# A change to a kernel

A Trainium2 kernel in raw Bass. Each change is traced through the code before it is run; then its result is given, and at the end why.

## The inputs

From the reference program:

~~~python
D_MODEL = 1024
BATCH = 1
SEQ = 1024
DEPTH = 1
D_MIX = D_MODEL
GROUP_WIDTH = D_MIX // 4
BLOCK_Q = 128
SB_HEADS = 4
SB_HEAD_DIM = GROUP_WIDTH // SB_HEADS
DA_HEADS = 4
DA_V_DIM = GROUP_WIDTH // DA_HEADS
DA_QK_DIM = DA_V_DIM // 2
DA_SUBLN_EPS = 1e-5
CONV_WIDTH = 3
RW_HEADS = 4
RW_HEAD_DIM = GROUP_WIDTH // RW_HEADS
RW_DECAY_RANK = 32
RW_A_RANK = 32
RW_GATE_RANK = 64
RW_LN_EPS = 64e-5
REL_BUCKETS = 32
REL_MAX_DIST = 128
N_EXPERTS = 16
N_EXPERT_GROUPS = 4
EXPERTS_PER_GROUP = N_EXPERTS // N_EXPERT_GROUPS
TOP_K = 2
D_EXPERT = 256
LN_EPS = 1e-5
DEEPNORM_ALPHA = (2 * DEPTH) ** 0.25
DEEPNORM_BETA = (8 * DEPTH) ** -0.25
SB_COLS = 3 * GROUP_WIDTH
DA_COLS = 3 * GROUP_WIDTH
SC_COLS = 3 * GROUP_WIDTH
RW_COLS = 3 * GROUP_WIDTH + RW_DECAY_RANK + RW_A_RANK + RW_GATE_RANK
P_IN = SB_COLS + DA_COLS + SC_COLS + RW_COLS
IN_SPLITS = [SB_COLS, SB_COLS + DA_COLS, SB_COLS + DA_COLS + SC_COLS]
kernel_name = 'hybrid_parallel_groups_grouped_moe'
~~~

The reference program's inputs, by name, type and shape:

~~~text
x: float32 [1, 1024, 1024]
w_in: float32 [1, 1024, 3200]
w_out: float32 [1, 1024, 1024]
da_lambda: float32 [1, 4, 32]
da_subln: float32 [1, 64]
sc_conv: float32 [1, 3, 256]
rw_mu: float32 [1, 896]
rw_vecs: float32 [1, 7, 256]
rw_w_up: float32 [1, 32, 256]
rw_a_up: float32 [1, 32, 256]
rw_g_up: float32 [1, 64, 256]
ln_gain: float32 [1, 2, 1024]
ln_bias: float32 [1, 2, 1024]
rel_bias: float32 [32, 4]
router_w: float32 [1024, 16]
router_b: float32 [16]
moe_w_in: float32 [1, 16, 1024, 512]
moe_w_down: float32 [1, 16, 256, 1024]
~~~

## The kernel

This version passes the check below. Parts that the changes do not touch are left out, as marked.

~~~python
import math
from contextlib import ExitStack, nullcontext
import numpy as np
import concourse.bass as bass
from concourse import mybir
F32 = mybir.dt.float32
I32 = mybir.dt.int32
ALU = mybir.AluOpType
ACT = mybir.ActivationFunctionType
AX = mybir.AxisListType
D, T, P = 1024, 1024, 128
KD = D // P
NT = T // P
GW = 256
HD = 64
RW_COLS = 3 * GW + 128
P_IN = 9 * GW + RW_COLS
NE, FE = 16, 256
EPG = 4
ALPHA = 2 ** 0.25
LAM_INIT = 0.8 - 0.6
DECAY = math.exp(-0.5)
NEG = -1e30
BLOCKS = NE + (2 * T - NE) // P
NBP = 32
SB0, DA0, SC0, RW0 = 0, 3 * GW, 6 * GW, 9 * GW
BUCKETS, MAX_DIST = 32, 128
LT5 = 3 * P
RW_SHARE = 3.0
IDENT, SU, UI, SL, ONES, BO, BM, M1, M1T, MB, NEGD, SCANM, NCST = 0, 1, 2, 3, 4, 5, 6, 7, 8, 9, 15, 16, 17
def constants():
    r = np.arange(P)
    row, col = r[:, None], r[None, :]
    c = np.zeros((P, NCST, P), np.float32)
    c[:, IDENT] = row == col
    c[:, SU] = row < col
    c[:, UI] = row <= col
    c[:, SL] = row > col
    c[:, ONES] = 1
    c[:, BO] = row // HD == col // HD
    c[:, BM] = (row // HD == col // HD) / HD
    def level(b):
        return (row // (2 * b) == col // (2 * b)) & (row // b % 2 == 1) & (col // b % 2 == 0)
    c[:, M1] = level(1)
    c[:, M1T] = level(1).T
    for n in range(6):
        c[:, MB + n] = level(2 << n)
    c[:, NEGD] = np.where(row > col, 0.0, NEG)
    c[:, SCANM] = np.broadcast_to(col != 0, (P, P))
    d = 2 * P - 1 - np.arange(LT5)
    n = np.maximum(d, 0)
    nf = np.maximum(n, 1).astype(np.float32)
    big = 16 + (np.log(nf / np.float32(16)) / np.float32(math.log(MAX_DIST / 16)) * np.float32(16)).astype(np.int32)
    bucket = np.where(n < 16, n, np.minimum(big, BUCKETS - 1))
    hot = np.zeros((BUCKETS + 1, LT5), np.float32)
    hot[bucket[d >= 0], np.nonzero(d >= 0)[0]] = 1
    hot[BUCKETS, d < 0] = NEG
    s = np.zeros((P, 64), np.float32)
    s[:, 0:NBP] = np.arange(NBP)
    s[0:32, 32] = -2.0
    s[32:, 32] = -1.0
    s[:, 33], s[:, 34], s[:, 35] = 64e-5, 1e-5, 1.0
    tok = (np.arange(NT)[None, :] * P + r[:, None]).astype(np.int32)
    return {"c_mats": c.reshape(P, NCST * P), "c_hot": hot, "c_small": s, "c_tok": tok}
def layer_kernel(nc, x, w_in, w_out, da_lambda, da_subln, sc_conv, rw_mu, rw_vecs, rw_w_up, rw_a_up, rw_g_up,
                 ln_gain, ln_bias, rel_bias, router_w, router_b, moe_w_in, moe_w_down,
                 c_mats, c_hot, c_small, c_tok, out):
    ctx = ExitStack()
    with ctx:
        ctx.enter_context(nc.allow_non_contiguous_dma("small parameter columns"))
        def sb(name, shape, dt=F32):
            return ctx.enter_context(nc.sbuf_tensor(name, shape, dt))
        def sem(name):
            return ctx.enter_context(nc.semaphore(name))
        bias_d = nc.dram_tensor("bias_d", [4, P * LT5], F32)
        x1_d = nc.dram_tensor("x1_d", [T, D], F32)
        y_d = nc.dram_tensor("y_d", [BLOCKS * P, D], F32)
        slot_d = nc.dram_tensor("slot_d", [NBP * P, 1], I32)
        cst = sb("cst", [P, NCST, P])
        small = sb("small", [P, 64])
        tok = sb("tok", [P, NT], I32)
        mu = sb("mu", [P, 7])
        vecs = sb("vecs", [P, 7, 2])
        conv = sb("conv", [P, 3, 2])
        subg = sb("subg", [P, 1])
        relb = sb("relb", [BUCKETS, 4])
        lp = sb("lp", [P, 4, 32])
        lam = sb("lam", [P, 8])
        low_up = sb("low_up", [P, GW])
        rwr = sb("rwr", [P, KD, NE])
        rbias = sb("rbias", [P, NE])
        dfac = sb("dfac", [P, 2, NT])
        smid = sb("smid", [P, 2, NT])
        stat = sb("stat", [P, 64])
        mixT = sb("mixT", [P, 8, T])
        qk = sb("qk", [P, 8, T])
        vt = sb("vt", [P, NT, 2 * GW])
        mid = sb("mid", [P, 6 * T + 7 * (T + 1)])
        sc = mid[:, 0:6 * T].rearrange("p (j t) -> p j t", j=6)
        rw = mid[:, 6 * T:].rearrange("p (j t) -> p j t", j=7)
        arena = sb("arena", [P, 16 * 1024])
        def region(at, *dims):
            n = 1
            for d in dims:
                n *= d
            v = arena[:, at:at + n]
            if len(dims) == 2:
                return v.rearrange("p (a b) -> p a b", a=dims[0])
            if len(dims) == 3:
                return v.rearrange("p (a b c) -> p a b c", a=dims[0], b=dims[1])
            return v
        def C(i):
            return cst[:, i, :]
        pz = [ctx.enter_context(nc.psum_tensor(f"pz{i}", [P, 1024], F32)) for i in range(2)]
        pb = [ctx.enter_context(nc.psum_tensor(f"pb{i}", [P, 512], F32)) for i in range(4)]
        bank = [pz[0][:, 0:512], pz[0][:, 512:1024], pz[1][:, 0:512], pz[1][:, 512:1024]] + [b[:, :] for b in pb]
        names = """kk_scale ln_done rw_rstd da_rstd mats_in consts zeroed x_turned xT_ready fill_done fill_evac mix_diff mixed low_exp low_ready aux_done aux_evac
            aux_devac conv_u conv_done sq_ready decay_ready decays bonus_ready rwe_done
            bias_up bias_rows bias_evac bias_st bias_far
            x_init rw_init mean_done centred squared var_done rw_out
            sb_z sb_soft sb_log sb_w da_z da_max da_prob da_factor da_scaled da_attn at_t at_wT at_o at_evac
            da_sq da_ms da_done lam_prod lam_exp rw_fill rw_evac rw_copied rw_vevac
            wout_in xr_in op_done op_sum ln_stat ln_norm ln_gain x1_ready x1_st x1_t x1_tev rl_done rl_ev route_exp route_sel cnt_done
            slot_zero slot_sc slot_in gather up_done exp_g gate_step gated h_t h_tev down_done y_ev xg_t xg_tev
            y_zero y_scaled fin_stat fin_norm fin_gain fin_ready out_st gb_in ids_ready vchain achain pchain""".split()
        S = {n: sem(n) for n in names}
        x_in = [sem(f"x_in{i}") for i in range(4)]
        w_arr = [sem(f"w_arr{i}") for i in range(4)]
        wv_in = sem("wv_in")
        t5_in = sem("t5_in")
        wd_in = [sem(f"wd_in{i}") for i in range(2)]
        we_in = [sem(f"we_in{i}") for i in range(2)]
        xg_in = [sem(f"xg_in{i}") for i in range(2)]
        y_st = [sem(f"y_st{i}") for i in range(2)]
        yg_in = [sem(f"yg_in{i}") for i in range(4)]
        block = ctx.enter_context(nc.Block())
        xT = region(0, KD, T)
        wring = region(8192, 4, KD, P)
        xs = region(12288, 4, T)
        wv = region(12288, KD, 512)
        tiles = []
        for s, c in ((6, 768), (2, 256), (3, 384), (0, 0), (1, 128), (4, 512), (5, 640)):
# ... lines 143 to 149 left out
        NTILE, V_AT = len(tiles), 13
        NFILL = 2 * NTILE + NT
        rw_order = [6, 2, 3, 0, 1, 4, 5]
        fills = [("f", t, half) for half in range(2) for t in range(4)]
        def fills_until(t):
            return t + 5 if t < 4 else 2 * t + 2 + (NT if t >= V_AT else 0)
# ... lines 156 to 166 left out
        NCONST = 17
        shared = [("LT", "RP"), ("X", "U"), ("RbT",), ("RkT",), ("XT",), ("AkT", "W", "NG")]
        cbs = [{n: region(h * 3328 + i * 512, 4, P) for i, names_ in enumerate(shared) for n in names_} for h in range(2)]
        for h in range(2):
            cbs[h]["AkV"] = region(h * 3328 + 3072, 4, HD)
        tm = {n: region(6656 + i * 512, 4, P) for i, n in enumerate("abkv")}
        st = rw[:, 6, 1:T + 1].rearrange("p (j n c) -> p j n c", j=2, n=NT)
        KEYS = ["LT", "L", "RbT", "AkT", "RkT", "AkV"]
# ... lines 175 to 185 left out
        NRW = len(rw_fills)
# ... lines 187 to 190 left out
        def da_logits(it, m):
            i = items[it][1]
            c0 = 512 * (it % 2) if i < 4 else 0
            return pz[m][:, c0:c0 + (i + 1) * P]
        items = [("sb", i, hh) for i in range(NT) for hh in range(4)] + [("da", i, hh) for i in range(NT) for hh in range(4)]
        NI, NSB = len(items), len(items) // 2
# ... lines 197 to 200 left out
        def evacuator(g):
            return "act" if rw_fills[g][2] in ("Ta", "Tb", "Tk", "Tv", "AkV", "U", "Y") else "dve"
        evacs = {e: [sum(evacuator(f) == e for f in range(g + 1)) for g in range(NRW)] for e in ("act", "dve")}
        def rw_operands(g):
            m, h, key = rw_fills[g]
            lev = int(key[-1]) if key[-1].isdigit() else 0
            need = {"AkV": "AkT", "U": "XT5", "RP": "U", "NG": "U", "S0": "NG", "S1": "S0", "Y": "S0"}.get(key)
            if key[0] == "W":
                need = f"X{lev - 1}" if lev else "LT"
            elif key[0] == "X":
                need = f"W{lev}"
            return max(g - 2, at[m, h, need] if need else 0)
        def parts(it):
            return 1 + items[it][1] // 4
        def make_plan():
            lanes = {}
            HOP = 0.4
            def add(eng, step, cost, *deps):
                lanes.setdefault((eng, step[0]), []).append((step, cost, [d for d in deps if d]))
            def vec(n):
                return 0.06 + n / 960
            def sca(n):
                return 0.2 + n / 1200
# ... lines 224 to 292 left out
            counted = ("z", "s", "t", "v")
            work = {r: sum(c for (e, k), q in lanes.items() if e == "pe" and k in (("rw",) if r else counted) for _, c, _ in q) for r in (True, False)}
            spent = {True: 0.0, False: 0.0}
            done, free = {}, {e: 0.0 for e in ("pe", "dve", "act", "pool", "sp")}
# ... lines 297 to 300 left out
            while len(done) < sum(map(len, lanes.values())):
# ... lines 302 to 312 left out
                key, eng, kind = best
                step, cost, _ = lanes[eng, kind][head[eng, kind]]
                head[eng, kind] += 1
                free[eng] = done[step] = key[0] + cost
                plan[eng].append(step)
                if eng == "pe" and kind in ("rw",) + counted:
                    spent[kind == "rw"] += cost
            return plan
        plan = make_plan()
        wout = mid[:, 0:8192].rearrange("p (k n) -> p k n", k=KD)
        x1T = mid[:, 8192:9216].rearrange("p (k t) -> p k t", k=KD)
        rms_sq, rms_dev = (mid[:, 9216 + 256 * k:9472 + 256 * k].rearrange("p (j t) -> p j t", j=2) for k in range(2))
        rms_bank = bank[7][:, 0:256]
        x1 = region(0, NT, T)
        gb = qk[:, 0:4, :]
        rt = region(8192, 768)
        rt2 = region(8960, 480)
        rl = region(9440, NT, NE)
        we = [mid[:, i * 6144:(i + 1) * 6144] for i in range(2)]
        weu = [w[:, 0:4096].rearrange("p (k n) -> p k n", k=KD) for w in we]
        wed = [w[:, 4096:6144].rearrange("p (k n) -> p k n", k=2) for w in we]
        xg = [mixT[:, i, :] for i in range(2)]
        xgT = [mixT[:, 2 + i, :].rearrange("p (k t) -> p k t", k=KD) for i in range(2)]
        yb = [mixT[:, 4 + i, :] for i in range(2)]
        hb = [mixT[:, 6, i * 512:i * 512 + 256] for i in range(2)]
        eb = [mixT[:, 6, i * 512 + 256:i * 512 + 512] for i in range(2)]
        hTb = [mixT[:, 7, i * 256:(i + 1) * 256].rearrange("p (k t) -> p k t", k=2) for i in range(2)]
        slots = sb("slots", [P, 2, NT], I32)
        gates = sb("gates", [P, 2, NT])
        ids = sb("ids", [P, NBP], I32)
        slot_tok = sb("slot_tok", [P, NBP], I32)
        def used_blocks(eng):
            return eng.value_load(ids[0:1, NBP - 1:NBP], min_val=NE, max_val=BLOCKS)
        def when_used(eng, used, b):
            return eng.If(used > b) if b >= NE else nullcontext()
        def sum_bufs(i):
            return mixT[:, 2 * (i % 4), :], mixT[:, 2 * (i % 4) + 1, :]
        def fin_stat(i):
            return [stat[:, 48 + 4 * (i % 4) + k:49 + 4 * (i % 4) + k] for k in range(4)]
        @block.sync
        def _(sp):
            const = S["consts"]
            sp.dma_start(cst[:, :, :], c_mats.rearrange("p (i c) -> p i c", c=P)).then_inc(S["mats_in"], 16)
            def load_w(t):
                if t >= 4:
                    sp.wait_ge(S["fill_done"], fills_until(t - 4))
                c0 = tiles[t][0]
                sp.dma_start(wring[:, t % 4], w_in[0, :, c0:c0 + P].rearrange("(k p) c -> p k c", p=P)).then_inc(w_arr[t % 4], 16)
            for i in range(NT):
# ... lines 362 to 364 left out
                if i % 2:
                    load_w(i // 2)
            sp.dma_start(small[:, :], c_small).then_inc(const, 16)
            sp.dma_start(tok[:, :], c_tok).then_inc(const, 16)
            sp.dma_start(mu[:, :], rw_mu.rearrange("o (j p) -> p (o j)", p=P)).then_inc(const, 16)
            sp.dma_start(hot, c_hot).then_inc(const, 16)
# ... lines 371 to 386 left out
            for t in range(4, NTILE):
                if t == 6:
                    sp.wait_ge(S["zeroed"], 1)
                    zeros = vt[:, 0:2, :].rearrange("p a n -> p (a n)").unsqueeze(1).to_broadcast([P, BLOCKS - NE, D])
                    sp.dma_start(y_d[NE * P:, :].rearrange("(b p) n -> p b n", p=P), zeros).then_inc(S["y_zero"], 16)
# ... lines 392 to 397 left out
            for h in range(4):
                src = bass.AP(bias_d, h * P * LT5 + P - 1, [[LT5 - 1, P], [1, 2 * P]])
                sp.dma_start(t5[:, h, :], src).then_inc(t5_in, 16)
            sp.wait_ge(S["sb_z"], NSB)
# ... lines 402 to 410 left out
            def load_up(b, e):
                if b >= 2:
                    sp.wait_ge(S["up_done"], b - 1)
                sp.dma_start(weu[b % 2], moe_w_in[0, bass.ds(e, 1), :, :].rearrange("o (k p) n -> p (o k) n", p=P)).then_inc(we_in[b % 2], 16)
            def load_down(b, e):
                if b >= 2:
                    sp.wait_ge(S["down_done"], b - 1)
                sp.dma_start(wed[b % 2], moe_w_down[0, bass.ds(e, 1), :, :].rearrange("o (k p) n -> p (o k) n", p=P)).then_inc(wd_in[b % 2], 16)
            def store_y(b):
                sp.wait_ge(S["y_ev"], 2 * (b + 1))
                sp.dma_start(y_d[b * P:(b + 1) * P, :], yb[b % 2]).then_inc(y_st[b % 2], 16)
            sp.wait_ge(S["op_done"], 2 * NT)
# ... lines 423 to 426 left out
            for b in range(1, BLOCKS):
                with when_used(sp, used, b):
                    e = sp.value_load(ids[0:1, b:b + 1], min_val=0, max_val=NE - 1)
                    load_up(b, e)
                    load_down(b, e)
                if b >= 2:
                    with when_used(sp, used, b - 2):
                        store_y(b - 2)
            for b in (BLOCKS - 2, BLOCKS - 1):
                with when_used(sp, used, b):
                    store_y(b)
            for i in range(NT):
                sp.wait_ge(S["fin_ready"], i + 1)
                sp.dma_start(out[0, i * P:(i + 1) * P, :], x1[:, i, :]).then_inc(S["out_st"], 16)
            sp.wait_ge(S["out_st"], 16 * NT)
        @block.gpsimd
        def _(pool):
            pool.memset(rw[:, :, 0:1], 0.0)
            pool.memset(vt[:, 0:2, :], 0.0)
            pool.memset(ids[:, :], 0).then_inc(S["zeroed"], 1)
            pool.wait_ge(S["zeroed"], 1)
            pool.dma_start(slot_d[:, :].rearrange("(b p) o -> p (b o)", p=P), ids[:, :]).then_inc(S["slot_zero"], 16)
            for m, s in enumerate(rw_order):
                pool.wait_ge(S["fill_evac"], fills_until(m))
                if m >= 4:
                    pool.wait_ge(S["mixed"], m - 3)
                pool.tensor_tensor(mixT[:, m % 4, :], rw[:, s, 0:T], rw[:, s, 1:T + 1], ALU.subtract).then_inc(S["mix_diff"], 1)
            pool.wait_ge(S["fill_evac"], 26)
            for j in range(2):
                pool.tensor_tensor(sc[:, 2 + j, :], sc[:, 2 + j, :], sc[:, 4 + j, :], ALU.mult).then_inc(S["conv_u"], 1)
            for step, n in plan["pool"]:
                if step == "init":
                    m, h = n // 2, n % 2
                    pool.wait_ge(S["rw_evac"], evacs["dve"][at[m, h, "L"]])
                    idb = C(IDENT).unsqueeze(1).to_broadcast([P, 4, P])
                    cb = cbs[h]
                    pool.tensor_tensor(cb["X"], cb["X"], idb, ALU.add)
                    pool.tensor_tensor(cb["XT"], cb["LT"], C(M1T).unsqueeze(1).to_broadcast([P, 4, P]), ALU.mult).then_inc(S["pchain"], 1)
                    pool.wait_ge(S["pchain"], n + 1)
                    pool.tensor_tensor(cb["XT"], cb["XT"], idb, ALU.add).then_inc(S["rw_init"], 1)
                else:
                    pool.wait_ge(S["ln_gain"], n + 1)
                    pool.tensor_tensor(x1[:, n, :], x1[:, n, :], gb[:, 1, :], ALU.add).then_inc(S["x1_ready"], 1)
            pool.wait_ge(S["ids_ready"], 1)
            pool.wait_ge(S["slot_zero"], 16)
            for i in range(NT):
                for s in range(2):
                    pool.indirect_dma_start(slot_d[:, :], bass.IndirectOffsetOnAxis(ap=slots[:, s, i:i + 1], axis=0),
                                            tok[:, i:i + 1], None).then_inc(S["slot_sc"], 16)
            pool.wait_ge(S["slot_sc"], 16 * 2 * NT)
            pool.dma_start(slot_tok[:, :], slot_d[:, :].rearrange("(b p) o -> p (b o)", p=P)).then_inc(S["slot_in"], 16)
            pool.wait_ge(S["slot_in"], 16)
            pool.wait_ge(S["x1_st"], 16 * NT)
            used = used_blocks(pool)
            for b in range(BLOCKS):
                with when_used(pool, used, b):
                    if b >= 2:
                        pool.wait_ge(S["xg_t"], b - 1)
                    pool.indirect_dma_start(xg[b % 2], None, x1_d[:, :],
                                            bass.IndirectOffsetOnAxis(ap=slot_tok[:, b:b + 1], axis=0)).then_inc(xg_in[b % 2], 16)
            for b in range(NE - 2, BLOCKS):
                with when_used(pool, used, b):
                    pool.wait_ge(y_st[b % 2], 16 * (b // 2 + 1))
            def token_rows(i):
                if i >= 4:
                    pool.wait_ge(S["fin_stat"], i - 3)
                for s in range(2):
                    pool.indirect_dma_start(sum_bufs(i)[s], None, y_d[:, :],
                                            bass.IndirectOffsetOnAxis(ap=slots[:, s, i:i + 1], axis=0)).then_inc(yg_in[i % 4], 16)
            for i in range(4):
                token_rows(i)
            for i in range(NT):
                if i + 4 < NT:
                    token_rows(i + 4)
                pool.wait_ge(S["fin_gain"], i + 1)
                pool.tensor_tensor(x1[:, i, :], x1[:, i, :], gb[:, 3, :], ALU.add).then_inc(S["fin_ready"], 1)
        @block.scalar
        def _(act):
            nc.scalar.preload_act_table_set("natural_log_exp_and_others")
            A = nc.scalar.activation
            def evac(n):
# ... lines 508 to 510 left out
                if kind == "v":
                    if t == 0:
                        act.wait_ge(S["y_zero"], 16)
                    A(vt[:, t, :], src, ACT.Copy).then_inc(S["fill_evac"], 1)
                else:
                    if t == V_AT and half == 0:
                        act.wait_ge(S["bias_st"], 16)
                    if n == NFILL - 8:
                        act.wait_ge(S["rwe_done"], 1)
                    A(tiles[t][1][:, half * 512:(half + 1) * 512], src, ACT.Copy, scale=tiles[t][2]).then_inc(S["fill_evac"], 1)
# ... lines 521 to 552 left out
            def soft(it):
                n, p = (items[it][1] + 1) * P, it % 2
                act.wait_ge(S["sb_z"], it + 1)
                if it >= 2:
                    act.wait_ge(S["sb_log"], it - 1)
                A(bufE[p][:, 0:n], pz[p][:, 0:n], ACT.Abs).then_inc(S["achain"], 1)
                links[0] += 2
                act.wait_ge(S["achain"], links[0] - 1)
                A(bufE[p][:, 0:n], bufE[p][:, 0:n], ACT.Exp, scale=-1.0).then_inc(S["achain"], 1)
                act.wait_ge(S["achain"], links[0])
                A(bufE[p][:, 0:n], bufE[p][:, 0:n], ACT.Ln, bias=1.0).then_inc(S["sb_soft"], 1)
            def probs(it, m):
                _, i, _ = items[it]
                n, p = (i + 1) * P, it % 2
                act.wait_ge(S["da_max"], 2 * (it - NSB) + m + 1)
                act.wait_ge(S["at_t"], turn_at[it - 1])
                A((bufS, bufE)[m][p][:, 0:n], da_logits(it, m), ACT.Exp, bias=stat[:, 16 + 4 * p + m:17 + 4 * p + m],
                  accum_out=stat[:, 18 + 4 * p + m:19 + 4 * p + m]).then_inc(S["da_prob"], 1)
            def turned_act(it, part):
                i, p = items[it][1], it % 2
                act.wait_ge(S["at_t"], turn_at[it] + part + 1)
                if it >= 2:
                    act.wait_ge(S["at_o"], it - 1)
                k0, k1 = 4 * part, min(i + 1, 4 * part + 4)
                A(bufT[p][:, k0:k1, :], bank[4][:, 0:(k1 - k0) * P].rearrange("p (k t) -> p k t", t=P), ACT.Copy).then_inc(S["at_wT"], 1)
# ... lines 578 to 593 left out
            def norm_part(buf, q):
                return buf[:, q // 2, q % 2 * 512:(q % 2 + 1) * 512]
            def normalise(i, stat_sem, norm_sem):
                mean, var, minus, rstd = fin_stat(i)
                act.wait_ge(stat_sem, i + 1)
                A(rstd, var, ACT.Ln, bias=small[:, 34:35]).then_inc(S["achain"], 1)
                act.wait_ge(S["achain"], links[0] + 1)
                A(rstd, rstd, ACT.Exp, scale=-0.5).then_inc(S["achain"], 1)
                act.wait_ge(S["achain"], links[0] + 2)
                A(var, minus, ACT.Copy, scale=rstd).then_inc(S["achain"], 1)
                links[0] += 3
                act.wait_ge(S["achain"], links[0])
                A(x1[:, i, :], x1[:, i, :], ACT.Identity, bias=var, scale=rstd).then_inc(norm_sem, 1)
            for step, *which in plan["act"]:
# ... lines 608 to 620 left out
                elif step == "le":
                    q, = which
                    act.wait_ge(S["var_done"], q + 1)
                    A(norm_part(S2, q), bank[7], ACT.Ln, bias=small[:, 33:34]).then_inc(S["rw_vevac"], 1)
                    act.wait_ge(S["rw_vevac"], q + 1)
                    A(norm_part(S2, q), norm_part(S2, q), ACT.Exp, scale=-0.5).then_inc(S["rw_rstd"], 1)
# ... lines 627 to 633 left out
                elif step == "dr":
                    i, = which
                    act.wait_ge(S["da_ms"], i + 1)
                    if i >= 1:
                        act.wait_ge(S["da_done"], i)
                    A(rms_dev, rms_bank.rearrange("p (j t) -> p j t", j=2), ACT.Ln, bias=small[:, 34:35]).then_inc(S["achain"], 1)
                    links[0] += 1
                    act.wait_ge(S["achain"], links[0])
# ... lines 642 to 665 left out
            def xg_copy(b):
                act.wait_ge(S["xg_t"], b + 1)
                if b >= 2:
                    act.wait_ge(S["up_done"], b - 1)
                for c in range(2):
                    a = A(xgT[b % 2][:, 4 * c:4 * c + 4, :], bank[c].rearrange("p (k t) -> p k t", t=P), ACT.Copy)
                a.then_inc(S["xg_tev"], 1)
            def gate_exp(b):
                act.wait_ge(S["up_done"], b + 1)
                A(eb[b % 2], bank[4 + b % 2][:, 0:FE], ACT.Exp, scale=-1.0).then_inc(S["exp_g"], 1)
            act.wait_ge(S["ids_ready"], 1)
            used = used_blocks(act)
            xg_copy(0)
            for b in range(BLOCKS):
# ... lines 680 to 684 left out
                with when_used(act, used, b):
                    act.wait_ge(S["h_t"], b + 1)
                    A(hTb[b % 2], bank[6][:, 0:FE].rearrange("p (k t) -> p k t", t=P), ACT.Copy).then_inc(S["h_tev"], 1)
                    act.wait_ge(S["down_done"], b + 1)
                    if b >= 2:
                        act.wait_ge(y_st[b % 2], 16 * (b // 2))
                    A(yb[b % 2][:, 0:512], bank[2], ACT.Copy).then_inc(S["y_ev"], 1)
            def scale_rows(i):
                act.wait_ge(yg_in[i % 4], 32 * (i // 4 + 1))
                ya, _ = sum_bufs(i)
                A(ya, ya, ACT.Copy, scale=gates[:, 0, i:i + 1]).then_inc(S["y_scaled"], 1)
# ... lines 696 to 701 left out
        def _(v):
            V = nc.vector
            chain = [0]
            def link(ins):
                chain[0] += 1
                ins.then_inc(S["vchain"], 1)
                v.wait_ge(S["vchain"], chain[0])
            TT, TS, STT = V.tensor_tensor, V.tensor_scalar, V.scalar_tensor_tensor
            def sigmoid(a):
                link(TS(a, a, 1.0, None, ALU.add))
                return V.reciprocal(a, a)
# ... lines 713 to 717 left out
            link(V.memset(bias_l, 1.0))
            V.tensor_copy(bias_l[0:BUCKETS], relb[:, :].unsqueeze(2).to_broadcast([BUCKETS, 4, P])).then_inc(S["bias_up"], 1)
            link(TT(lp[:, 0:3:2, :], lp[:, 0:3:2, :], lp[:, 1:4:2, :], ALU.mult))
            V.tensor_reduce(lam[:, 0:2], lp[:, 0:3:2, :], AX.X, ALU.add).then_inc(S["lam_prod"], 1)
            v.wait_ge(S["lam_exp"], 1)
            link(TT(lam[:, 4:5], lam[:, 3:4], lam[:, 2:3], ALU.subtract))
# ... lines 724 to 728 left out
            for h in range(4):
                v.wait_ge(S["bias_rows"], h + 1)
                V.tensor_copy(stat[:, 8 + h:9 + h], bank[h][:, 0:1]).then_inc(S["bias_far"], 1)
                v.wait_ge(S["bias_far"], h + 1)
                TS(brows[:, h, :], bank[h][:, 0:LT5], stat[:, 8 + h:9 + h], None, ALU.subtract).then_inc(S["bias_evac"], 1)
            for m, s in enumerate(rw_order):
                v.wait_ge(S["mix_diff"], m + 1)
                STT(rw[:, s, 1:T + 1], mixT[:, m % 4, :], mu[:, s:s + 1], rw[:, s, 1:T + 1], ALU.mult, ALU.add).then_inc(S["mixed"], 1)
            v.wait_ge(S["low_exp"], 1)
            for lo, hi in ((0, 32), (64, 128)):
                last = sigmoid(rw[lo:hi, 6, 1:T + 1])
            link(last)
            TS(rw[0:32, 6, 1:T + 1], rw[0:32, 6, 1:T + 1], 2.0, -1.0, ALU.mult, ALU.add).then_inc(S["low_ready"], 1)
            v.wait_ge(S["aux_evac"], 4)
            link(sigmoid(M01))
# ... lines 744 to 770 left out
            for q in range(4):
                j, half = q // 2, q % 2
                v.wait_ge(S["aux_done"], 12 + q + 1)
                TS(S2[:, j, half * 512:(half + 1) * 512], bank[q], 1e-24, None, ALU.max).then_inc(S["aux_devac"], 1)
            v.wait_ge(S["kk_scale"], 1)
            link(TT(S1, S1, S2, ALU.mult))
# ... lines 777 to 798 left out
            def bc(i):
                return C(i).unsqueeze(1).to_broadcast([P, 4, P])
            def rw_ev(g):
# ... lines 802 to 806 left out
                if key == "LT":
                    TT(b["LT"], src, bc(SU), ALU.mult).then_inc(done, 1)
                elif key == "L":
                    TT(b["X"], src, bc(M1), ALU.mult).then_inc(done, 1)
                elif key in ("RbT", "AkT", "RkT"):
                    TT(b[key], src, bc(SU if key == "AkT" else UI), ALU.mult).then_inc(done, 1)
                elif key[0] == "W":
                    TT(b["W"], src, bc(MB + int(key[1])), ALU.mult).then_inc(done, 1)
                elif key[0] == "X":
                    if key == "X0":
# ... lines 817 to 824 left out
                elif key == "NG":
                    for n2 in range(2):
                        d = dfac[lo:hi, :, 2 * m + n2:2 * m + n2 + 1].to_broadcast([HD, 2, HD])
                        TT(b["NG"][lo:hi, 2 * n2:2 * n2 + 2, 0:HD], src[lo:hi, 2 * n2:2 * n2 + 2, 0:HD], d, ALU.mult)
                    TT(b["NG"][lo:hi, :, HD:P], src[lo:hi, :, HD:P], C(IDENT)[lo:hi, lo:hi].unsqueeze(1).to_broadcast([HD, 4, HD]), ALU.add).then_inc(done, 1)
                else:
                    n2 = int(key[1])
# ... lines 832 to 837 left out
            def centre(q):
                v_ = rV[:, q // 2, q % 2 * 512:(q % 2 + 1) * 512]
                v.wait_ge(S["mean_done"], q + 1)
                TT(v_, v_, bank[6], ALU.subtract).then_inc(S["centred"], 1)
            def rw_finish(q):
                j, h_ = q // 2, slice(q % 2 * 512, (q % 2 + 1) * 512)
                v_ = rV[:, j, h_]
                v.wait_ge(S["rw_rstd"], q + 1)
                link(TT(v_, v_, S2[:, j, h_], ALU.mult))
                link(TS(v_, v_, vecs[:, 5, j:j + 1], vecs[:, 6, j:j + 1], ALU.mult, ALU.add))
                link(TT(v_, v_, S3[:, j, h_], ALU.add))
                TT(M67[:, j, h_], v_, M67[:, j, h_], ALU.mult).then_inc(S["rw_out"], 1)
            def stick(it, step):
# ... lines 851 to 861 left out
                else:
                    link(TT(bufS[p][:, 0:n], pz[p][:, 0:n], bufE[p][:, 0:n], ALU.subtract))
                    TT(bufS[p][:, q0:n], bufS[p][:, q0:n], C(NEGD), ALU.add).then_inc(S["sb_log"], 1)
            def logits(it, m):
                _, i, hh = items[it]
                n, p = (i + 1) * P, it % 2
                near = min(n, 2 * P)
                z = da_logits(it, m)
                if it == NSB and m == 0:
                    v.wait_ge(t5_in, 64)
                v.wait_ge(S["da_z"], 2 * (it - NSB) + m + 1)
                link(TT(z[:, n - near:n], z[:, n - near:n], t5[:, hh, 2 * P - near:2 * P], ALU.add))
                V.tensor_reduce(stat[:, 16 + 4 * p + m:17 + 4 * p + m], z, AX.X, ALU.max, negate=True).then_inc(S["da_max"], 1)
            def combine(it, step):
                _, i, hh = items[it]
                n, p = (i + 1) * P, it % 2
                r = stat[:, 40 + 4 * p:44 + 4 * p]
                if step == "c1":
                    v.wait_ge(S["da_prob"], 2 * (it - NSB) + 2)
                    link(V.reciprocal(r[:, 0:2], stat[:, 18 + 4 * p:20 + 4 * p]))
                    TT(r[:, 2:3], r[:, 1:2], lam[:, 4:5], ALU.mult).then_inc(S["da_factor"], 1)
                else:
                    v.wait_ge(S["da_scaled"], it - NSB + 1)
                    STT(bufS[p][:, 0:n], bufE[p][:, 0:n], r[:, 2:3], bufS[p][:, 0:n], ALU.mult, ALU.add).then_inc(S["da_attn"], 1)
            link(V.memset(st[:, :, 0, :], 0.0))
            def gain(i, l, norm_sem, done):
                v.wait_ge(norm_sem, i + 1)
                TT(x1[:, i, :], x1[:, i, :], gb[:, 2 * l, :], ALU.mult).then_inc(done, 1)
            def row_stats(i, done):
                bn = stat[:, 0:12].rearrange("p (c k) -> p c k", k=6)
                for c in range(2):
                    last = V.bn_stats(bn[:, c, :], x1[:, i, c * 512:(c + 1) * 512])
                link(last)
                mean, _, minus, _ = fin_stat(i)
                link(V.bn_aggr(stat[:, 48 + 4 * (i % 4):50 + 4 * (i % 4)], bn))
                TS(minus, mean, -1.0, None, ALU.mult).then_inc(done, 1)
            for step, *which in plan["dve"]:
                if step == "rwe":
# ... lines 900 to 917 left out
                elif step == "sum":
# ... lines 919 to 922 left out
                    h_ = slice(c * 512, (c + 1) * 512)
                    STT(x1[:, i, h_], x1[:, i, h_], ALPHA, bank[6 + c], ALU.mult, ALU.add).then_inc(S["op_sum"], 1)
                elif step == "st":
                    i, = which
# ... lines 927 to 940 left out
            def r3(n):
                return rt[:, n * 128:(n + 1) * 128].rearrange("p (i e) -> p i e", i=NT)
# ... lines 943 to 958 left out
            def ranks(val, rank, n):
                for j in range(EPG):
                    last = V.memset(rank[:, :, j], float(EPG - 1 - j))
                link(last)
                for a in range(EPG):
                    for b in range(a + 1, EPG):
                        link(TT(cmp_[:, 0:n], val[:, :, a], val[:, :, b], ALU.is_ge))
                        TT(rank[:, :, b], rank[:, :, b], cmp_[:, 0:n], ALU.add)
                        link(TT(rank[:, :, a], rank[:, :, a], cmp_[:, 0:n], ALU.subtract))
            rk4 = rk.rearrange("p i (g j) -> p (i g) j", j=EPG)
            ranks(s4, rk4, 32)
            ranks(gs.rearrange("p (i g) -> p i g", g=EPG), grk.rearrange("p (i g) -> p i g", g=EPG), NT)
            link(TS(rk, rk, 2.0, None, ALU.is_lt))
            link(TS(grk, grk, 1.0, None, ALU.is_lt))
            TT(rk4, rk4, grk.unsqueeze(2).to_broadcast([P, 32, EPG]), ALU.mult).then_inc(S["route_sel"], 1)
            v.wait_ge(S["route_sel"], 1)
            link(TT(cmb, aff, rk, ALU.mult))
            den = rt2[:, 320:328]
            link(V.tensor_reduce(den, cmb, AX.X, ALU.add))
            link(V.reciprocal(den, den))
            v.wait_ge(S["cnt_done"], 1)
            tot = bank[1][:, 0:128].rearrange("p (i e) -> p i e", i=NT)
            toff = tmp
            link(V.memset(toff[:, 0, :], 0.0))
            for i in range(NT - 1):
                link(TT(toff[:, i + 1, :], toff[:, i, :], tot[:, i, :], ALU.add))
            cnt, nb, ends, starts = (rt2[:, 336 + 16 * k:352 + 16 * k] for k in range(4))
            link(TT(cnt, toff[:, NT - 1, :], tot[:, NT - 1, :], ALU.add))
            link(V.memset(nb, 1.0))
            for j in range(1, NT):
                link(STT(nb, cnt, float(P * j), nb, ALU.is_gt, ALU.add))
            link(V.tensor_tensor_scan(ends, cst[:, ONES, 0:NE], nb, 0.0, ALU.mult, ALU.add))
            link(TT(starts, ends, nb, ALU.subtract))
            link(TS(starts, starts, float(P), 1.0, ALU.mult, ALU.add))
            link(TT(pos, toff, bank[0][:, 0:128].rearrange("p (i e) -> p i e", i=NT), ALU.add))
            link(TT(pos, pos, starts.unsqueeze(1).to_broadcast([P, NT, NE]), ALU.add))
            link(TT(pos, pos, rk, ALU.mult))
            hi, lo = rt2[:, 400:408], rt2[:, 408:416]
            V.tensor_reduce(hi, pos, AX.X, ALU.max)
            link(V.tensor_reduce(lo, pos, AX.X, ALU.add))
            link(TT(lo, lo, hi, ALU.subtract))
            for s, w in enumerate((hi, lo)):
                link(TT(tmp, pos, w.unsqueeze(2).to_broadcast([P, NT, NE]), ALU.is_equal))
                link(TT(tmp, tmp, cmb, ALU.mult))
                link(V.tensor_reduce(gates[:, s, :], tmp, AX.X, ALU.add))
                link(TT(gates[:, s, :], gates[:, s, :], den, ALU.mult))
                link(TS(w, w, -1.0, None, ALU.add))
                V.tensor_copy(slots[:, s, :], w)
            eh = mixT[:, 7, 0:NBP * NE].rearrange("p (b e) -> p b e", b=NBP)
            v.wait_ge(S["op_done"], 2 * NT)
            link(TT(eh, small[:, 0:NBP].unsqueeze(2).to_broadcast([P, NBP, NE]), ends.unsqueeze(1).to_broadcast([P, NBP, NE]), ALU.is_ge))
            ef = rt2[:, 416:448]
            link(V.tensor_reduce(ef, eh, AX.X, ALU.add))
            link(TS(ef, ef, float(NE - 1), None, ALU.min))
            link(V.tensor_copy(ef[:, NBP - 1:NBP], ends[:, NE - 1:NE]))
            v.wait_ge(S["slot_zero"], 16)
            V.tensor_copy(ids[:, :], ef).then_inc(S["ids_ready"], 1)
            def gated(b):
                v.wait_ge(S["exp_g"], b + 1)
                g, e, h = bank[4 + b % 2], eb[b % 2], hb[b % 2]
                if b >= 2:
                    v.wait_ge(S["h_t"], b - 1)
                TS(e, e, 1.0, None, ALU.add).then_inc(S["gate_step"], 1)
                v.wait_ge(S["gate_step"], 3 * b + 1)
                V.reciprocal(e, e).then_inc(S["gate_step"], 1)
                v.wait_ge(S["gate_step"], 3 * b + 2)
                TT(e, e, g[:, 0:FE], ALU.mult).then_inc(S["gate_step"], 1)
                v.wait_ge(S["gate_step"], 3 * b + 3)
                TT(h, e, g[:, FE:2 * FE], ALU.mult).then_inc(S["gated"], 1)
            v.wait_ge(S["ids_ready"], 1)
            used = used_blocks(v)
            gated(0)
            for b in range(BLOCKS):
                if b + 1 < BLOCKS:
                    with when_used(v, used, b + 1):
                        gated(b + 1)
                with when_used(v, used, b):
                    v.wait_ge(S["down_done"], b + 1)
                    if b >= 2:
                        v.wait_ge(y_st[b % 2], 16 * (b // 2))
                    V.tensor_copy(yb[b % 2][:, 512:1024], bank[3]).then_inc(S["y_ev"], 1)
            for i in range(NT):
                v.wait_ge(S["y_scaled"], i + 1)
                ya, yb2 = sum_bufs(i)
                s = x1[:, i, :]
                link(STT(ya, yb2, gates[:, 1, i:i + 1], ya, ALU.mult, ALU.add))
                link(STT(s, s, ALPHA, ya, ALU.mult, ALU.add))
                row_stats(i, S["fin_stat"])
                if i >= 1:
# ... lines 1048 to 1050 left out
        def _(pe):
            MM = nc.tensor.matmul
            def turn(o, i):
                return nc.tensor.transpose(o, i, C(IDENT))
            pe.wait_ge(S["mats_in"], 16)
            def turn_x(n):
                i, c = n // 2, n % 2
                if c == 0:
                    pe.wait_ge(x_in[i % 4], 16 * (i // 4 + 1))
                if n >= 4:
                    pe.wait_ge(S["xT_ready"], n - 3)
                for k in range(4):
                    last = turn(bank[n % 4][:, k * P:(k + 1) * P], xs[:, i % 4, (4 * c + k) * P:(4 * c + k + 1) * P])
                last.then_inc(S["x_turned"], 1)
# ... lines 1065 to 1169 left out
            def rw_means(q):
                if q == 0:
                    pe.wait_ge(S["rw_evac"], evacs["dve"][NRW - 1])
                    pe.wait_ge(S["rw_copied"], evacs["act"][NRW - 1])
                else:
                    pe.wait_ge(S["centred"], q)
                MM(bank[6], C(BM), rV[:, q // 2, q % 2 * 512:(q % 2 + 1) * 512], start=True, stop=True).then_inc(S["mean_done"], 1)
            def rw_variances(q):
                pe.wait_ge(S["squared"], q + 1)
                if q >= 1:
                    pe.wait_ge(S["rw_vevac"], q)
                MM(bank[7], C(BM), S1[:, q // 2, q % 2 * 512:(q % 2 + 1) * 512], start=True, stop=True).then_inc(S["var_done"], 1)
            def sb_scores(it):
                _, i, hh = items[it]
                h, j, n, p = hh % 2, hh // 2, (i + 1) * P, it % 2
                if it >= 2:
                    pe.wait_ge(S["sb_log"], it - 1)
                lo = HD * h
                for c in range(0, n, 512):
                    e = min(n, c + 512)
                    last = MM(pz[p][:, c:e], qk[lo:lo + HD, j, i * P:(i + 1) * P], qk[lo:lo + HD, 2 + j, c:e], start=True, stop=True)
                last.then_inc(S["sb_z"], 1)
# ... lines 1192 to 1217 left out
            def values(it, part):
                kind, i, hh = items[it]
                h, p = hh % 2, it % 2
                lo, v0 = HD * h, (GW if kind == "da" else 0) + hh * HD
                pe.wait_ge(S["at_wT"], turn_at[it] + part + 1)
                if part == 0 and it >= 2:
                    pe.wait_ge(S["at_evac"], it - 1)
                for k in range(4 * part, min(i + 1, 4 * part + 4)):
                    last = MM(bank[5][lo:lo + HD, (it % 4) * P:(it % 4 + 1) * P], vt[:, k, v0:v0 + HD], bufT[p][:, k, :], start=k == 0, stop=k == i)
                if part == i // 4:
                    last.then_inc(S["at_o"], 1)
            def mean_squares(i):
                pe.wait_ge(S["da_sq"], i + 1)
                if i >= 1:
                    pe.wait_ge(S["da_rstd"], i)
                if i >= 2:
                    pe.wait_ge(S["op_sum"], 2 * i - 2)
                MM(rms_bank, C(BM), mid[:, 9216:9472], start=True, stop=True).then_inc(S["da_ms"], 1)
            def project(i, c, part):
                if part == 0:
                    if i == 0 and c == 0:
                        pe.wait_ge(S["wout_in"], 16)
                        pe.wait_ge(S["centred"], 4)
# ... lines 1241 to 1249 left out
            def turn_x1(i):
                pe.wait_ge(S["x1_ready"], i + 1)
                pe.wait_ge(S["at_evac"], NI)
                if i >= 1:
                    pe.wait_ge(S["x1_tev"], i)
                for k in range(KD):
                    last = turn(bank[4 + k // 4][:, (k % 4) * P:(k % 4 + 1) * P], x1[:, i, k * P:(k + 1) * P])
                last.then_inc(S["x1_t"], 1)
            def router(i):
                pe.wait_ge(S["x1_tev"], i + 1)
                if i >= 1:
                    pe.wait_ge(S["rl_ev"], i)
                for k in range(KD):
                    last = MM(bank[0][:, 0:NE], x1T[:, k, :], rwr[:, k, :], start=k == 0, stop=k == KD - 1)
                last.then_inc(S["rl_done"], 1)
            steps = {"rw": rw_pe, "mn": rw_means, "vr": rw_variances, "z": sb_scores, "s": da_scores, "t": turn_weights, "v": values,
                     "dm": mean_squares, "pj": project, "ro": turn_x1, "rm": router}
            for step, *which in plan["pe"]:
                steps[step](*which)
            pe.wait_ge(S["route_sel"], 1)
            selm = rt[:, 256:384]
            pe.wait_ge(S["rl_ev"], NT)
            MM(bank[0][:, 0:128], C(SU), selm, start=True, stop=True)
            MM(bank[1][:, 0:128], C(ONES), selm, start=True, stop=True).then_inc(S["cnt_done"], 1)
            def gather_turn(b):
                pe.wait_ge(xg_in[b % 2], 16 * (b // 2 + 1))
                if b >= 1:
                    pe.wait_ge(S["xg_tev"], b)
                for k in range(KD):
                    last = turn(bank[k // 4][:, (k % 4) * P:(k % 4 + 1) * P], xg[b % 2][:, k * P:(k + 1) * P])
                last.then_inc(S["xg_t"], 1)
            def up(b):
                pe.wait_ge(S["xg_tev"], b + 1)
                pe.wait_ge(we_in[b % 2], 16 * (b // 2 + 1))
                if b >= 2:
                    pe.wait_ge(S["gated"], b - 1)
                for k in range(KD):
                    last = MM(bank[4 + b % 2], xgT[b % 2][:, k, :], weu[b % 2][:, k, :], start=k == 0, stop=k == KD - 1)
                last.then_inc(S["up_done"], 1)
            def down(b):
                pe.wait_ge(S["gated"], b + 1)
                if b >= 1:
                    pe.wait_ge(S["h_tev"], b)
                for k in range(2):
                    last = turn(bank[6][:, k * P:(k + 1) * P], hb[b % 2][:, k * P:(k + 1) * P])
                last.then_inc(S["h_t"], 1)
                pe.wait_ge(S["h_tev"], b + 1)
                pe.wait_ge(wd_in[b % 2], 16 * (b // 2 + 1))
                if b >= 1:
                    pe.wait_ge(S["y_ev"], 2 * b)
                for c in range(2):
                    for k in range(2):
                        last = MM(bank[2 + c], hTb[b % 2][:, k, :], wed[b % 2][:, k, c * 512:(c + 1) * 512], start=k == 0, stop=k == 1)
                last.then_inc(S["down_done"], 1)
            pe.wait_ge(S["ids_ready"], 1)
            used = used_blocks(pe)
# ... lines 1306 to 1314 left out
_INS = ['x', 'w_in', 'w_out', 'da_lambda', 'da_subln', 'sc_conv', 'rw_mu', 'rw_vecs', 'rw_w_up', 'rw_a_up', 'rw_g_up',
        'ln_gain', 'ln_bias', 'rel_bias', 'router_w', 'router_b', 'moe_w_in', 'moe_w_down']
def kernel(**inputs):
# ... lines 1318 to 1320 left out
    arrays, args = {}, []
    values = {n: np.ascontiguousarray(inputs[n]) for n in _INS}
    values.update(constants())
    for name, a in values.items():
        arrays[f"in_{name}"] = a
        args.append(nc.dram_tensor(f"in_{name}", a.shape, mybir.dt.from_np(a.dtype), kind="ExternalInput").ap())
    args.append(nc.dram_tensor("out_0", (1, T, D), F32, kind="ExternalOutput").ap())
# ... lines 1328 to 1331 left out
~~~

## The check

Each version is built for the chip and then run in the instruction-level simulator with its race detector on. The run must end, and the outputs must be finite and agree with the reference within bounds. A version can fail by a data race, a semaphore race, a deadlock, NaN or inf, wrong values, a read of memory that it has not written, or a refusal by the build. The simulator fills memory that was never written with NaN and refuses most reads of bytes that still belong to an earlier tile.

## Change 1, to the kernel above

~~~diff
--- before.py
+++ after.py
@@ -27,7 +27,7 @@
 BUCKETS, MAX_DIST = 32, 128
 LT5 = 3 * P
 RW_SHARE = 3.0
-IDENT, SU, UI, SL, ONES, BO, BM, M1, M1T, MB, NEGD, SCANM, NCST = 0, 1, 2, 3, 4, 5, 6, 7, 8, 9, 15, 16, 17
+IDENT, SU, UI, SL, ONES, BO, BM, M1, M1T, MB, NEGD, IOTA, NCST = 0, 1, 2, 3, 4, 5, 6, 7, 8, 9, 15, 16, 17
 def constants():
     r = np.arange(P)
     row, col = r[:, None], r[None, :]
@@ -46,7 +46,7 @@
     for n in range(6):
         c[:, MB + n] = level(2 << n)
     c[:, NEGD] = np.where(row > col, 0.0, NEG)
-    c[:, SCANM] = np.broadcast_to(col != 0, (P, P))
+    c[:, IOTA] = np.broadcast_to(col, (P, P))
     d = 2 * P - 1 - np.arange(LT5)
     n = np.maximum(d, 0)
     nf = np.maximum(n, 1).astype(np.float32)
@@ -75,7 +75,6 @@
         bias_d = nc.dram_tensor("bias_d", [4, P * LT5], F32)
         x1_d = nc.dram_tensor("x1_d", [T, D], F32)
         y_d = nc.dram_tensor("y_d", [BLOCKS * P, D], F32)
-        slot_d = nc.dram_tensor("slot_d", [NBP * P, 1], I32)
         cst = sb("cst", [P, NCST, P])
         small = sb("small", [P, 64])
         tok = sb("tok", [P, NT], I32)
@@ -121,7 +120,7 @@
             sb_z sb_soft sb_log sb_w da_z da_max da_prob da_factor da_scaled da_attn at_t at_wT at_o at_evac
             da_sq da_ms da_done lam_prod lam_exp rw_fill rw_evac rw_copied rw_vevac
             wout_in xr_in op_done op_sum ln_stat ln_norm ln_gain x1_ready x1_st x1_t x1_tev rl_done rl_ev route_exp route_sel cnt_done
-            slot_zero slot_sc slot_in gather up_done exp_g gate_step gated h_t h_tev down_done y_ev xg_t xg_tev
+            slot_hot slot_sum up_done exp_g gate_step gated h_t h_tev down_done y_ev xg_t xg_tev
             y_zero y_scaled fin_stat fin_norm fin_gain fin_ready out_st gb_in ids_ready vchain achain pchain""".split()
         S = {n: sem(n) for n in names}
         x_in = [sem(f"x_in{i}") for i in range(4)]
@@ -328,6 +327,8 @@
         rt = region(8192, 768)
         rt2 = region(8960, 480)
         rl = region(9440, NT, NE)
+        place_hot = region(10240, 2 * NT, P).rearrange("p (s i) c -> p s i c", s=2)
+        blk_hot = region(12288, 2 * NT, NBP).rearrange("p (s i) b -> p s i b", s=2)
         we = [mid[:, i * 6144:(i + 1) * 6144] for i in range(2)]
         weu = [w[:, 0:4096].rearrange("p (k n) -> p k n", k=KD) for w in we]
         wed = [w[:, 4096:6144].rearrange("p (k n) -> p k n", k=2) for w in we]
@@ -442,10 +443,8 @@
         @block.gpsimd
         def _(pool):
             pool.memset(rw[:, :, 0:1], 0.0)
-            pool.memset(vt[:, 0:2, :], 0.0)
-            pool.memset(ids[:, :], 0).then_inc(S["zeroed"], 1)
+            pool.memset(vt[:, 0:2, :], 0.0).then_inc(S["zeroed"], 1)
             pool.wait_ge(S["zeroed"], 1)
-            pool.dma_start(slot_d[:, :].rearrange("(b p) o -> p (b o)", p=P), ids[:, :]).then_inc(S["slot_zero"], 16)
             for m, s in enumerate(rw_order):
                 pool.wait_ge(S["fill_evac"], fills_until(m))
                 if m >= 4:
@@ -468,14 +467,6 @@
                     pool.wait_ge(S["ln_gain"], n + 1)
                     pool.tensor_tensor(x1[:, n, :], x1[:, n, :], gb[:, 1, :], ALU.add).then_inc(S["x1_ready"], 1)
             pool.wait_ge(S["ids_ready"], 1)
-            pool.wait_ge(S["slot_zero"], 16)
-            for i in range(NT):
-                for s in range(2):
-                    pool.indirect_dma_start(slot_d[:, :], bass.IndirectOffsetOnAxis(ap=slots[:, s, i:i + 1], axis=0),
-                                            tok[:, i:i + 1], None).then_inc(S["slot_sc"], 16)
-            pool.wait_ge(S["slot_sc"], 16 * 2 * NT)
-            pool.dma_start(slot_tok[:, :], slot_d[:, :].rearrange("(b p) o -> p (b o)", p=P)).then_inc(S["slot_in"], 16)
-            pool.wait_ge(S["slot_in"], 16)
             pool.wait_ge(S["x1_st"], 16 * NT)
             used = used_blocks(pool)
             for b in range(BLOCKS):
@@ -997,6 +988,8 @@
             V.tensor_reduce(hi, pos, AX.X, ALU.max)
             link(V.tensor_reduce(lo, pos, AX.X, ALU.add))
             link(TT(lo, lo, hi, ALU.subtract))
+            place, blk = (rt2[:, 448 + 16 * k:464 + 16 * k] for k in range(2))
+            tokf = rt2[:, 288:296]
             for s, w in enumerate((hi, lo)):
                 link(TT(tmp, pos, w.unsqueeze(2).to_broadcast([P, NT, NE]), ALU.is_equal))
                 link(TT(tmp, tmp, cmb, ALU.mult))
@@ -1004,6 +997,18 @@
                 link(TT(gates[:, s, :], gates[:, s, :], den, ALU.mult))
                 link(TS(w, w, -1.0, None, ALU.add))
                 V.tensor_copy(slots[:, s, :], w)
+            both = rt2[:, 400:416]
+            link(TS(blk, both, 1.0 / P, None, ALU.mult))
+            starts_before = blk_hot.rearrange("p s i b -> p (s i) b")
+            link(TT(starts_before, blk.unsqueeze(2).to_broadcast([P, 2 * NT, NBP]), small[:, 0:NBP].unsqueeze(1).to_broadcast([P, 2 * NT, NBP]), ALU.is_ge))
+            link(V.tensor_reduce(blk, starts_before, AX.X, ALU.add))
+            link(TS(blk, blk, -1.0, None, ALU.add))
+            link(STT(place, blk, -float(P), both, ALU.mult, ALU.add))
+            link(V.tensor_copy(tokf, tok[:, :]))
+            for s in range(2):
+                TT(place_hot[:, s], C(IOTA).unsqueeze(1).to_broadcast([P, NT, P]), place[:, s * NT:(s + 1) * NT].unsqueeze(2).to_broadcast([P, NT, P]), ALU.is_equal)
+                link(TT(blk_hot[:, s], small[:, 0:NBP].unsqueeze(1).to_broadcast([P, NT, NBP]), blk[:, s * NT:(s + 1) * NT].unsqueeze(2).to_broadcast([P, NT, NBP]), ALU.is_equal))
+                TT(blk_hot[:, s], blk_hot[:, s], tokf.unsqueeze(2).to_broadcast([P, NT, NBP]), ALU.mult).then_inc(S["slot_hot"], 1)
             eh = mixT[:, 7, 0:NBP * NE].rearrange("p (b e) -> p b e", b=NBP)
             v.wait_ge(S["op_done"], 2 * NT)
             link(TT(eh, small[:, 0:NBP].unsqueeze(2).to_broadcast([P, NBP, NE]), ends.unsqueeze(1).to_broadcast([P, NBP, NE]), ALU.is_ge))
@@ -1011,7 +1016,8 @@
             link(V.tensor_reduce(ef, eh, AX.X, ALU.add))
             link(TS(ef, ef, float(NE - 1), None, ALU.min))
             link(V.tensor_copy(ef[:, NBP - 1:NBP], ends[:, NE - 1:NE]))
-            v.wait_ge(S["slot_zero"], 16)
+            v.wait_ge(S["slot_sum"], 1)
+            V.tensor_copy(slot_tok[:, :], bank[2][:, 0:NBP])
             V.tensor_copy(ids[:, :], ef).then_inc(S["ids_ready"], 1)
             def gated(b):
                 v.wait_ge(S["exp_g"], b + 1)
@@ -1271,6 +1277,11 @@
             pe.wait_ge(S["rl_ev"], NT)
             MM(bank[0][:, 0:128], C(SU), selm, start=True, stop=True)
             MM(bank[1][:, 0:128], C(ONES), selm, start=True, stop=True).then_inc(S["cnt_done"], 1)
+            for s in range(2):
+                pe.wait_ge(S["slot_hot"], s + 1)
+                for i in range(NT):
+                    last = MM(bank[2][:, 0:NBP], place_hot[:, s, i, :], blk_hot[:, s, i, :], start=s == 0 and i == 0, stop=s == 1 and i == NT - 1)
+            last.then_inc(S["slot_sum"], 1)
             def gather_turn(b):
                 pe.wait_ge(xg_in[b % 2], 16 * (b // 2 + 1))
                 if b >= 1:
~~~

### Trace

1. Hunks, in order.
- Constant slot 16 is renamed `SCANM` to `IOTA` and now holds the column index.
- `slot_d` is dropped; semaphores `slot_zero slot_sc slot_in gather` go, `slot_hot slot_sum` come.
- New arena views: `place_hot` at 10240 (16 × 128), `blk_hot` at 12288 (16 × 32).
- Pool: the `ids` memset and the `slot_d` zero DMA go; `zeroed` moves to the `vt` memset.
- Pool: the scatter and the read-back into `slot_tok` go.
- DVE: `place`, `blk` in `rt2[:, 448:480]`, `tokf` in `rt2[:, 288:296]`, then floor arithmetic and one-hots.
- DVE: waits on `slot_sum`, copies `bank[2][:, 0:32]` into `slot_tok`, then writes `ids`.
- PE: 16 matmuls into `bank[2][:, 0:32]`.

2. Removed names. Does printed code still read `C(SCANM)` or `S["gather"]`? No printed line does; the one printed scan uses `cst[:, ONES, 0:NE]`. Lines 744 to 770, 777 to 798 and others are left out, so they cannot be checked. `zeroed` still reaches 1, now on the `vt` memset, which is what SP's `y_zero` DMA reads. `ids` is written whole by `V.tensor_copy(ids[:, :], ef)` before any `value_load`, each of which follows an `ids_ready` wait where printed.

3. Space. `rl` covers 9440 to 9568. `place_hot` covers 10240 to 12288 and `blk_hot` 12288 to 12800, inside the 16384 arena and clear of `x1` (0 to 8192), `rt` (8192 to 8960) and `rt2` (8960 to 9440). `blk` ends at `rt2` column 480, the last one. The definitions of `bufS`, `bufE`, `bufT` are left out; earlier attention use ends behind `turn_x1`'s `at_evac >= NI`, which precedes the router and therefore `cnt_done`, which DVE waits on before the new code. `tokf` at 288:296 lies below `den` (320:328); the views of lines 943 to 958 are left out.

4. Arithmetic. After the loop `hi` and `lo` hold slot numbers (position minus 1), and `both = rt2[:, 400:416]` is `hi` then `lo`. Slot 0: 0/128 = 0, `is_ge` holds for b = 0 only, count 1, `blk` 0, `place` 0. Slot 300: 2.34, count 3, `blk` 2, `place` 44. `BLOCKS` = 16 + 2032 // 128 = 31, so the last slot is 3967: 30.99, count 31, `blk` 30, `place` 127. Division by 128 is exact in fp32. The matmul gives out[c, b] = sum over p of `place_hot[p, c]` × `blk_hot[p, b]`, the token in slot b·128 + c. Slots are unique, empty slots give token 0, as the zero fill did before. The layout matches the old `"(b p) o -> p (b o)"` read-back.

5. DVE chain into the new code. `both` is last written by `link(TS(w, w, -1.0, ...))`, so the first new `TS` reads it in order. `starts_before` is linked before the reduce, and the reduce is linked before `blk_hot[:, 0]` is overwritten. `place`, `blk` and `tokf` are all linked. In the loop, `TT(place_hot[:, s], ...)` has no increment; the next `TT` is linked and the third carries `slot_hot`. The Trainium skill page "PSUM — Partial Sum Buffer" states that the VectorE queue is strict FIFO and that an engine-attached increment fires on completion. `tok` arrives on `consts`, whose DVE wait falls in left-out lines. Operands are SBUF, all start at partition 0, and are at most three-dimensional.

6. PE counts. `slot_hot` runs 1, 2; PE waits 1 for s = 0 and 2 for s = 1. `start` is set only at (0, 0) and `stop` only at (1, 7), one group in one bank, all 128 partitions and 32 columns. PE issues `cnt_done` first, DVE needs it before `slot_hot`, PE needs `slot_hot` before `slot_sum`, DVE needs `slot_sum` before `ids_ready`, and PE waits on `ids_ready` afterwards. That is a line without a cycle.

7. Bank 2, earlier users. `bank[2]` is `pz[1][:, 0:512]`, last used for attention logits, read by ACT in `probs`. Those reads feed `da_prob`, the transposes, `values` and `at_evac`, and PE waits `at_evac >= NI` in `turn_x1`. DVE's read of `bank[0]` and `bank[1]` touches other banks. This closes.

8. Bank 2, later users. DVE reads it in `V.tensor_copy(slot_tok[:, :], bank[2][:, 0:NBP])` after `slot_sum >= 1`. PE next writes it in `down(0)`, which waits `gated >= 1`, many linked DVE instructions later (`gate_step` waits). The read is finished by then. A 4-byte PSUM read with a cast into int32 SBUF is legal for VectorE.

9. `slot_tok` into Pool. The removed block took three waits with it: `slot_zero`, `slot_sc >= 256`, `slot_in >= 16`. The reader is now `indirect_dma_start(xg[b % 2], ..., ap=slot_tok[:, b:b + 1])` behind `ids_ready >= 1` and `x1_st >= 128`. Is the write covered? The `slot_tok` copy carries no increment of its own; the increment sits on the next DVE instruction, the `ids` copy. The two copies touch different bytes, so no same-engine read-after-write arises between them. Cover for Pool comes from the in-order VectorE queue of step 5: the increment belongs to the instruction issued directly after the write. The Trainium skill page "VectorE: DVE Perf Modes" warns that the DRAIN after a DVE op is no visibility fence for a same-engine read; here the reader is another engine behind a semaphore from a later instruction.

10. `slots` into Pool. `token_rows` reads it much later, also after `ids_ready`, which follows both `slots` copies in the DVE queue.

11. Gather destination. `xg[b]` is `mixT[:, 0:2]`, read by `project`. DVE still waits `op_done >= 16` before `eh`, ahead of `ids_ready`, so the first gather follows the last projection read. `eh` in `mixT[:, 7]` is unchanged. `x1_d` stays covered by `x1_st >= 128`. Trip b = 0 reads column 0 and trip b = 30 column 30, all inside the 32 written.

12. Later writes over 10240 to 12800. The printed expert buffers live in `mid` and `mixT`, so none lands on the one-hots while PE reads them.

13. Weighing. The printed lines give exact indices, ordered PSUM use and no cycle. The riskiest new access is Pool's read of `slot_tok`, closed by `V.tensor_copy(ids[:, :], ef).then_inc(S["ids_ready"], 1)` with Pool's wait on it. The remaining doubt lies in left-out lines: a surviving reader of slot 16 and the `rt2` views near column 288. The forecast is a pass.

Verdict before the run: it passes the check (chance of passing: 72 in 100).

### Result

The version passed the check.

## Why change 1 passed

A near version failed with a data race:

~~~text
RaceCondition: Single-core race (core 0)
READ(mid) without proper synchronization with prior op WRITE(mid) which is Pool instruction #5, but this READ is only synchronized with Pool instructions through #4.
Prior Instruction I-1000 :  PL Memset out=[dt.float32@mid_set+6144:[[13319, 128], [1025, 7]]] mode=Const constant=0 
Current Instruction I-1003 :  PL TensorTensor wait:S[fill_evac]>=5 out=[dt.float32@mixT_set:[[8192, 128], [1, 1024]]] in=[dt.float32@mid_set+12294:[[13319, 128], [1, 1024]], dt.float32@mid_set+12295:[[13319, 128], [1, 1024]]] op=AluOpType.subtract  update:S[mix_diff]++1
~~~

From that version to this one:

~~~diff
--- before.py
+++ after.py
@@ -445,4 +445,5 @@
             pool.memset(rw[:, :, 0:1], 0.0)
             pool.memset(vt[:, 0:2, :], 0.0).then_inc(S["zeroed"], 1)
+            pool.wait_ge(S["zeroed"], 1)
             for m, s in enumerate(rw_order):
                 pool.wait_ge(S["fill_evac"], fills_until(m))
~~~

The first hunk of the Pool block removed the `ids` memset and the `slot_d` zero DMA, so `pool.wait_ge(S["zeroed"], 1)` looks left over. It has a second job. `pool.memset(rw[:, :, 0:1], 0.0)` writes column 0 of `rw`, and the first `tensor_tensor` (s = 6) reads `rw[:, s, 0:T]`.

The near version lacks only that wait. Its message names the pair. I-1000 is the memset at `mid_set+6144` (7 columns, step 1025), and I-1003 reads from `mid_set+12294`, which is 6144 + 6 × 1025. The read waits only on `fill_evac >= 5`, an ACT count.

The rule comes from the message: a Pool read of an earlier Pool write needs synchronisation, and program order does not supply it. The Trainium skill page "GPSIMD Engine Reference" also says consecutive Pool instructions are no barrier, though its measured case is partitions written by a different core, which these operands do not show.

The change moved the increment onto the `vt` memset, issued after the `rw` memset, and kept the wait, which the checker accepts as covering both. The original kernel was protected the same way, through the `ids` memset. The outputs, which depend on the slot arithmetic, agreed with the reference. A chip run was not run.

The trace in hindsight. Steps 4 and 9 carried the forecast: the floor arithmetic (slot 3967 gives block 30, place 127) and the cover of `slot_tok` by `ids_ready` both held in the simulator. Step 2 saw `zeroed` only as the guard for SP's `y_zero` DMA and missed that Pool's own wait orders the `rw` memset before the first subtract, the spot where the near version failed. Steps 2, 3, 5 and 7 rested on left-out lines: readers of slot 16, the `rt2` views near column 288, the `consts` wait and the attention buffers. The pass settles these for the simulator.

To carry over. When a DMA or memset is removed from a Pool block, check what the neighbouring `wait_ge` also orders before dropping it. A self-wait can be the line that covers an earlier Pool write read by a later Pool instruction.
